# Low halves of every third MLP weight piece formed by a scalar negation and an accumulating DMA, with the readiness bookkeeping for weight pieces reworked

A Trainium2 kernel in raw Bass, reviewed for correctness before it was run.

## The reference

~~~python
import jax, jax.numpy as jnp
from jax import lax
import numpy as np
import math
D_MODEL = 2048
BATCH = 1
SEQ = 256
DEPTH = 1
CHUNK = 64
Q_BLOCK = 128
N_MIXERS = 3
RMS_EPS = 1e-6
SB_HEADS = 16
SB_HEAD_DIM = D_MODEL // SB_HEADS
HG_HEADS = 16
HG_KEY_DIM = D_MODEL // HG_HEADS
HG_VAL_DIM = D_MODEL // HG_HEADS
HG_WIDTH = HG_HEADS * HG_KEY_DIM
MLA_HEADS = 16
MLA_NOPE = 128
MLA_ROPE = 64
MLA_V = 128
MLA_Q_RANK = 768
MLA_KV_RANK = 512
ROPE_THETA = 10000.0
D_FF = 4 * D_MODEL
def _n_layers_of(m):
    return len(range(m, DEPTH, N_MIXERS))
def rms_norm(x, g):
    xf = x.astype(jnp.float32)
    y = xf * lax.rsqrt(jnp.mean(xf * xf, axis=-1, keepdims=True) + RMS_EPS)
    return (y * g.astype(jnp.float32)).astype(x.dtype)
def _sweep_query_blocks(block_fn, queries):
    B, S = queries[0].shape[:2]
    nb = S // Q_BLOCK
    blocked = tuple(a.reshape(B, nb, Q_BLOCK, *a.shape[2:]).swapaxes(0, 1) for a in queries)
    starts = jnp.arange(nb, dtype=jnp.int32) * Q_BLOCK
    out = lax.map(lambda xs: block_fn(xs[0], *xs[1]), (starts, blocked))
    return out.swapaxes(0, 1).reshape(B, S, *out.shape[3:])
def stick_breaking_mixer(h, w_qkv, w_o):
    B, S, _ = h.shape
    qkv = h @ w_qkv
    q, k, v = [a.reshape(B, S, SB_HEADS, SB_HEAD_DIM) for a in jnp.split(qkv, 3, axis=-1)]
    key_idx = jnp.arange(S)
    scale = SB_HEAD_DIM ** -0.5
    def block(q0, qb):
        z = jnp.einsum('bqhd,bkhd->bhqk', qb, k).astype(jnp.float32) * scale
        t = q0 + jnp.arange(Q_BLOCK)
        mask = key_idx[None, :] < t[:, None]
        log_one_minus = jnp.where(mask, -jax.nn.softplus(z), 0.0)
        after = lax.cumsum(log_one_minus, axis=3, reverse=True) - log_one_minus
        A = jnp.where(mask, jnp.exp(jax.nn.log_sigmoid(z) + after), 0.0)
        return jnp.einsum('bhqk,bkhd->bqhd', A.astype(v.dtype), v)
    o = _sweep_query_blocks(block, (q,))
    return o.reshape(B, S, SB_HEADS * SB_HEAD_DIM) @ w_o
def hgrn2_mixer(h, w_in, g_norm, w_o, lb):
    B, S, _ = h.shape
    N = S // CHUNK
    proj = h @ w_in
    q, fz, i, g = jnp.split(proj, [HG_WIDTH, 2 * HG_WIDTH, 2 * HG_WIDTH + HG_HEADS * HG_VAL_DIM], axis=-1)
    fz = fz.astype(jnp.float32)
    log_f = jnp.logaddexp(jnp.log(lb), jnp.log1p(-lb) + jax.nn.log_sigmoid(fz))
    k = (1.0 - lb) * jax.nn.sigmoid(-fz)
    def to_chunks(a, d):
        return a.astype(jnp.float32).reshape(B, N, CHUNK, HG_HEADS, d).transpose(1, 0, 3, 2, 4)
    xs = (to_chunks(q, HG_KEY_DIM), to_chunks(k, HG_KEY_DIM),
          to_chunks(i, HG_VAL_DIM), to_chunks(log_f, HG_KEY_DIM))
    causal = jnp.tril(jnp.ones((CHUNK, CHUNK), dtype=bool))[None, None, :, :, None]
    def step(state, chunk):
        qc, kc, vc, lfc = chunk
        b = jnp.cumsum(lfc, axis=2)
        b_last = b[:, :, -1:, :]
        o_inter = jnp.einsum('bhtc,bhcv->bhtv', qc * jnp.exp(b), state)
        diff = jnp.where(causal, b[:, :, :, None, :] - b[:, :, None, :, :], -jnp.inf)
        scores = jnp.einsum('bhtc,bhsc,bhtsc->bhts', qc, kc, jnp.exp(diff))
        o_intra = jnp.einsum('bhts,bhsv->bhtv', scores, vc)
        new_state = (jnp.exp(b_last[:, :, 0, :])[..., None] * state
                     + jnp.einsum('bhsc,bhsv->bhcv', kc * jnp.exp(b_last - b), vc))
        return new_state, o_inter + o_intra
    state0 = jnp.zeros((B, HG_HEADS, HG_KEY_DIM, HG_VAL_DIM), jnp.float32)
    _, o = lax.scan(step, state0, xs)
    o = o.transpose(1, 0, 3, 2, 4).reshape(B, S, HG_HEADS, HG_VAL_DIM)
    o = o * lax.rsqrt(jnp.mean(o * o, axis=-1, keepdims=True) + RMS_EPS) * g_norm.astype(jnp.float32)
    o = o.reshape(B, S, HG_HEADS * HG_VAL_DIM) * jax.nn.silu(g.astype(jnp.float32))
    return o.astype(h.dtype) @ w_o
def _rope_cos_sin(positions):
    inv_freq = ROPE_THETA ** (-jnp.arange(0, MLA_ROPE, 2, dtype=jnp.float32) / MLA_ROPE)
    ang = positions.astype(jnp.float32)[..., None] * inv_freq
    return jnp.cos(ang), jnp.sin(ang)
def _apply_rope(x, cos, sin):
    x1, x2 = jnp.split(x.astype(jnp.float32), 2, axis=-1)
    return jnp.concatenate([x1 * cos - x2 * sin, x1 * sin + x2 * cos], axis=-1).astype(x.dtype)
def mla_mixer(h, positions, w_dkv, q_norm, kv_norm, w_uq, w_ukv, w_o):
    B, S, _ = h.shape
    c_q, c_kv, k_pe = jnp.split(h @ w_dkv, [MLA_Q_RANK, MLA_Q_RANK + MLA_KV_RANK], axis=-1)
    c_q = rms_norm(c_q, q_norm)
    c_kv = rms_norm(c_kv, kv_norm)
    q = (c_q @ w_uq).reshape(B, S, MLA_HEADS, MLA_NOPE + MLA_ROPE)
    q_nope, q_pe = q[..., :MLA_NOPE], q[..., MLA_NOPE:]
    kv = (c_kv @ w_ukv).reshape(B, S, MLA_HEADS, MLA_NOPE + MLA_V)
    k_nope, v = kv[..., :MLA_NOPE], kv[..., MLA_NOPE:]
    cos, sin = _rope_cos_sin(positions)
    q_pe = _apply_rope(q_pe, cos[:, :, None, :], sin[:, :, None, :])
    k_pe = _apply_rope(k_pe, cos, sin)
    key_chunk = jnp.arange(S) // CHUNK
    scale = (MLA_NOPE + MLA_ROPE) ** -0.5
    def block(q0, qn, qp):
        s = (jnp.einsum('bqhd,bkhd->bhqk', qn, k_nope)
             + jnp.einsum('bqhr,bkr->bhqk', qp, k_pe)).astype(jnp.float32) * scale
        q_chunk = (q0 + jnp.arange(Q_BLOCK)) // CHUNK
        mask = key_chunk[None, :] <= q_chunk[:, None]
        p = jax.nn.softmax(jnp.where(mask, s, -jnp.inf), axis=-1)
        return jnp.einsum('bhqk,bkhd->bqhd', p.astype(v.dtype), v)
    o = _sweep_query_blocks(block, (q_nope, q_pe))
    return o.reshape(B, S, MLA_HEADS * MLA_V) @ w_o
def sq_relu_mlp(h, w1, w2):
    return jnp.square(jax.nn.relu(h @ w1)) @ w2
def first_inputs(seed: int = 0) -> dict:
    key = jax.random.key(seed)
    ks = jax.random.split(key, 20)
    n_sb, n_hg, n_mla = _n_layers_of(0), _n_layers_of(1), _n_layers_of(2)
    def w(k, shape, fan_in):
        return jax.random.normal(k, shape, jnp.float32) * (fan_in ** -0.5)
    def gain(k, shape):
        return 1.0 + 0.02 * jax.random.normal(k, shape, jnp.float32)
    return {
        "x": jax.random.normal(ks[0], (BATCH, SEQ, D_MODEL), jnp.float32),
        "positions": jnp.broadcast_to(jnp.arange(SEQ, dtype=jnp.int32), (BATCH, SEQ)),
        "norm_mix": gain(ks[1], (DEPTH, D_MODEL)),
        "norm_mlp": gain(ks[2], (DEPTH, D_MODEL)),
        "final_norm": gain(ks[3], (D_MODEL,)),
        "sb_w_qkv": w(ks[4], (n_sb, D_MODEL, 3 * SB_HEADS * SB_HEAD_DIM), D_MODEL),
        "sb_w_o": w(ks[5], (n_sb, SB_HEADS * SB_HEAD_DIM, D_MODEL), SB_HEADS * SB_HEAD_DIM),
        "hg_w_in": w(ks[6], (n_hg, D_MODEL, 3 * HG_WIDTH + HG_HEADS * HG_VAL_DIM), D_MODEL),
        "hg_lb_logits": 0.5 * jax.random.normal(ks[7], (DEPTH, HG_WIDTH), jnp.float32),
        "hg_g_norm": gain(ks[8], (n_hg, HG_VAL_DIM)),
        "hg_w_o": w(ks[9], (n_hg, HG_HEADS * HG_VAL_DIM, D_MODEL), HG_HEADS * HG_VAL_DIM),
        "mla_w_dkv": w(ks[10], (n_mla, D_MODEL, MLA_Q_RANK + MLA_KV_RANK + MLA_ROPE), D_MODEL),
        "mla_q_norm": gain(ks[11], (n_mla, MLA_Q_RANK)),
        "mla_kv_norm": gain(ks[12], (n_mla, MLA_KV_RANK)),
        "mla_w_uq": w(ks[13], (n_mla, MLA_Q_RANK, MLA_HEADS * (MLA_NOPE + MLA_ROPE)), MLA_Q_RANK),
        "mla_w_ukv": w(ks[14], (n_mla, MLA_KV_RANK, MLA_HEADS * (MLA_NOPE + MLA_V)), MLA_KV_RANK),
        "mla_w_o": w(ks[15], (n_mla, MLA_HEADS * MLA_V, D_MODEL), MLA_HEADS * MLA_V),
        "mlp_w1": w(ks[16], (DEPTH, D_MODEL, D_FF), D_MODEL),
        "mlp_w2": w(ks[17], (DEPTH, D_FF, D_MODEL), D_FF),
    }
def first_block(x, positions, norm_mix, norm_mlp, final_norm, sb_w_qkv, sb_w_o, hg_w_in,
              hg_lb_logits, hg_g_norm, hg_w_o, mla_w_dkv, mla_q_norm, mla_kv_norm,
              mla_w_uq, mla_w_ukv, mla_w_o, mlp_w1, mlp_w2):
    p_lb = jax.nn.softmax(hg_lb_logits.astype(jnp.float32), axis=0)
    lb_all = jnp.cumsum(p_lb, axis=0) - p_lb[0]
    h = x
    for i in range(DEPTH):
        m, j = i % N_MIXERS, i // N_MIXERS
        a = rms_norm(h, norm_mix[i])
        if m == 0:
            y = stick_breaking_mixer(a, sb_w_qkv[j], sb_w_o[j])
        elif m == 1:
            y = hgrn2_mixer(a, hg_w_in[j], hg_g_norm[j], hg_w_o[j], lb_all[i])
        else:
            y = mla_mixer(a, positions, mla_w_dkv[j], mla_q_norm[j], mla_kv_norm[j],
                          mla_w_uq[j], mla_w_ukv[j], mla_w_o[j])
        h = h + y
        h = h + sq_relu_mlp(rms_norm(h, norm_mlp[i]), mlp_w1[i], mlp_w2[i])
    return rms_norm(h, final_norm)
LEFT_CHUNKS = 8
BAND = LEFT_CHUNKS + 1
MIX_WIDTH = D_MODEL
ATTN_WIDTH = MIX_WIDTH // 2
POOL_WIDTH = MIX_WIDTH - ATTN_WIDTH
HEAD_DIM = 128
N_HEADS = ATTN_WIDTH // HEAD_DIM
REL_CLIP = 128
POOL_WINDOWS = (2, 4, 8, 16)
N_POOL_GROUPS = len(POOL_WINDOWS)
POOL_GROUP = POOL_WIDTH // N_POOL_GROUPS
IN_WIDTH = 3 * ATTN_WIDTH + POOL_WIDTH
D_FF_2 = 5632
CONV_WIDTH = 3
NORM_EPS = 1e-6
def rms_norm_2(x, g):
    xf = x.astype(jnp.float32)
    y = xf * lax.rsqrt(jnp.mean(xf * xf, axis=-1, keepdims=True) + NORM_EPS)
    return (y * g.astype(jnp.float32)).astype(x.dtype)
def _band_bias_index():
    q_pos = np.arange(CHUNK) + LEFT_CHUNKS * CHUNK
    k_pos = np.arange(BAND * CHUNK)
    rel = np.clip(q_pos[:, None] - k_pos[None, :], -REL_CLIP, REL_CLIP)
    return (rel + REL_CLIP).astype(np.int32)
def chunked_attention(q, k, v, rel_bias):
    B, S, H, Dh = q.shape
    N = S // CHUNK
    qc = q.reshape(B, N, CHUNK, H, Dh)
    pad = ((0, 0), (LEFT_CHUNKS * CHUNK, 0), (0, 0), (0, 0))
    kc = jnp.pad(k, pad).reshape(B, N + LEFT_CHUNKS, CHUNK, H, Dh)
    vc = jnp.pad(v, pad).reshape(B, N + LEFT_CHUNKS, CHUNK, H, Dh)
    scale = 1.0 / math.sqrt(Dh)
    scores = jnp.concatenate(
        [jnp.einsum('bnqhd,bnkhd->bnhqk', qc, kc[:, j:j + N],
                    preferred_element_type=jnp.float32) for j in range(BAND)],
        axis=-1) * scale
    bias = rel_bias.astype(jnp.float32)[:, _band_bias_index()]
    scores = scores + bias[None, None]
    key_chunk = np.repeat(np.arange(BAND), CHUNK)
    valid = (jnp.arange(N)[:, None] + key_chunk[None, :]) >= LEFT_CHUNKS
    scores = jnp.where(valid[None, :, None, None, :], scores, jnp.float32(-1e30))
    probs = jax.nn.softmax(scores, axis=-1).astype(v.dtype)
    out = 0.0
    for j in range(BAND):
        out = out + jnp.einsum('bnhqk,bnkhd->bnqhd',
                               probs[..., j * CHUNK:(j + 1) * CHUNK], vc[:, j:j + N])
    return out.reshape(B, S, H, Dh)
def multiscale_pool(u, pool_w, pool_scale):
    B, S, _ = u.shape
    uf = u.astype(jnp.float32)
    cs = jnp.cumsum(uf, axis=1)
    pos_count = jnp.arange(1, S + 1, dtype=jnp.float32)
    groups = []
    for g, w in enumerate(POOL_WINDOWS):
        sl = slice(g * POOL_GROUP, (g + 1) * POOL_GROUP)
        csg = cs[..., sl]
        shifted = jnp.pad(csg, ((0, 0), (w, 0), (0, 0)))[:, :S]
        count = jnp.minimum(pos_count, jnp.float32(w))[None, :, None]
        groups.append((csg - shifted) / count - uf[..., sl])
    pooled = jnp.stack(groups, axis=2).astype(u.dtype)
    mixed = jnp.einsum('bsgc,gcd->bsgd', pooled, pool_w).reshape(B, S, POOL_WIDTH)
    return mixed * pool_scale
def causal_dwconv(u, conv_w, conv_b):
    S = u.shape[1]
    up = jnp.pad(u, ((0, 0), (CONV_WIDTH - 1, 0), (0, 0)))
    out = conv_b
    for t in range(CONV_WIDTH):
        out = out + up[:, t:t + S] * conv_w[t]
    return out
def second_inputs(seed: int = 0) -> dict:
    key = jax.random.key(seed)
    ks = jax.random.split(key, 16)
    f32 = jnp.float32
    nrm = lambda k, shape, s: jax.random.normal(k, shape, f32) * s
    gain = lambda k, n: 1.0 + 0.02 * jax.random.normal(k, (DEPTH, n), f32)
    return {
        "x": nrm(ks[0], (BATCH, SEQ, D_MODEL), 1.0),
        "pre_mix_g": gain(ks[1], D_MODEL),
        "w_in": nrm(ks[2], (DEPTH, D_MODEL, IN_WIDTH), D_MODEL ** -0.5),
        "rel_bias": nrm(ks[3], (DEPTH, N_HEADS, 2 * REL_CLIP + 1), 0.1),
        "pool_w": nrm(ks[4], (DEPTH, N_POOL_GROUPS, POOL_GROUP, POOL_GROUP), POOL_GROUP ** -0.5),
        "pool_scale": gain(ks[5], POOL_WIDTH),
        "w_o": nrm(ks[6], (DEPTH, MIX_WIDTH, D_MODEL), MIX_WIDTH ** -0.5),
        "post_mix_g": gain(ks[7], D_MODEL),
        "pre_ffn_g": gain(ks[8], D_MODEL),
        "w_up": nrm(ks[9], (DEPTH, D_MODEL, 2 * D_FF_2), D_MODEL ** -0.5),
        "conv_w": nrm(ks[10], (DEPTH, CONV_WIDTH, 2 * D_FF_2), CONV_WIDTH ** -0.5),
        "conv_b": nrm(ks[11], (DEPTH, 2 * D_FF_2), 0.01),
        "w_down": nrm(ks[12], (DEPTH, D_FF_2, D_MODEL), D_FF_2 ** -0.5),
        "post_ffn_g": gain(ks[13], D_MODEL),
    }
def second_block(x, pre_mix_g, w_in, rel_bias, pool_w, pool_scale, w_o, post_mix_g,
              pre_ffn_g, w_up, conv_w, conv_b, w_down, post_ffn_g):
    B, S, _ = x.shape
    for l in range(DEPTH):
        h = rms_norm_2(x, pre_mix_g[l])
        z = h @ w_in[l]
        q = z[..., :ATTN_WIDTH].reshape(B, S, N_HEADS, HEAD_DIM)
        k = z[..., ATTN_WIDTH:2 * ATTN_WIDTH].reshape(B, S, N_HEADS, HEAD_DIM)
        v = z[..., 2 * ATTN_WIDTH:3 * ATTN_WIDTH].reshape(B, S, N_HEADS, HEAD_DIM)
        u = z[..., 3 * ATTN_WIDTH:]
        a = chunked_attention(q, k, v, rel_bias[l]).reshape(B, S, ATTN_WIDTH)
        p = multiscale_pool(u, pool_w[l], pool_scale[l])
        m = jnp.concatenate([a, p], axis=-1) @ w_o[l]
        x = x + rms_norm_2(m, post_mix_g[l])
        h = rms_norm_2(x, pre_ffn_g[l])
        up = causal_dwconv(h @ w_up[l], conv_w[l], conv_b[l])
        y = (jax.nn.gelu(up[..., :D_FF_2], approximate=True) * up[..., D_FF_2:]) @ w_down[l]
        x = x + rms_norm_2(y, post_ffn_g[l])
    return x
def setup_inputs(seed=0):
    out = dict(first_inputs(seed))
    for name, value in second_inputs(seed + 1).items():
        if name != "x":
            out[name + "_2"] = value
    return out
def reference(
    x, positions, norm_mix, norm_mlp, final_norm, sb_w_qkv, sb_w_o, hg_w_in, hg_lb_logits,
    hg_g_norm, hg_w_o, mla_w_dkv, mla_q_norm, mla_kv_norm, mla_w_uq, mla_w_ukv, mla_w_o, mlp_w1,
    mlp_w2, pre_mix_g_2, w_in_2, rel_bias_2, pool_w_2, pool_scale_2, w_o_2, post_mix_g_2,
    pre_ffn_g_2, w_up_2, conv_w_2, conv_b_2, w_down_2, post_ffn_g_2,
):
    x = first_block(
        x, positions, norm_mix, norm_mlp, final_norm, sb_w_qkv, sb_w_o, hg_w_in, hg_lb_logits,
        hg_g_norm, hg_w_o, mla_w_dkv, mla_q_norm, mla_kv_norm, mla_w_uq, mla_w_ukv, mla_w_o,
        mlp_w1, mlp_w2,
    )
    return second_block(
        x, pre_mix_g_2, w_in_2, rel_bias_2, pool_w_2, pool_scale_2, w_o_2, post_mix_g_2,
        pre_ffn_g_2, w_up_2, conv_w_2, conv_b_2, w_down_2, post_ffn_g_2,
    )
_drawn_inputs = setup_inputs
def setup_inputs(seed=0):
    import zlib
    import numpy as np
    out = dict(_drawn_inputs(seed))
    spreads = {}
    factors = {'norm_mix': 3.372,
     'norm_mlp': 2.848,
     'pre_mix_g_2': 3.315,
     'rel_bias_2': 4.647,
     'pool_scale_2': 3.78,
     'post_mix_g_2': 3.456,
     'pre_ffn_g_2': 3.311,
     'conv_b_2': 6.974,
     'post_ffn_g_2': 4.804}
    for name, (base, spread) in spreads.items():
        noise = np.random.default_rng([zlib.crc32(name.encode()), seed]).standard_normal(out[name].shape)
        drawn = base * np.exp(spread * noise) if base else spread * noise
        out[name] = __import__('jax').numpy.asarray(drawn.astype(out[name].dtype))
    for name, factor in factors.items():
        out[name] = (out[name] * factor).astype(out[name].dtype)
    return out
~~~

## The kernel before

This version passed the check below.

Parts that the change does not touch are left out, as marked.

~~~python
import concourse.bass as bass
from concourse import mybir
from contextlib import ExitStack
F32 = mybir.dt.float32
F32R = mybir.dt.float32r
ALU = mybir.AluOpType
ACT = mybir.ActivationFunctionType
MAX_X = mybir.AxisListType.X
KT = 16
TOK = 256
STRIP = 512
NRAW = 6
NW = 5
LEAD = NW - 1
HELD = 4
EPS = 1e-6
QSCALE = 128.0 ** -0.5
WINDOWS = (2, 4, 8, 16)
BLOCKS = ((0, 0), (0, 1), (1, 1))
SPANS = ((slice(0, 128), 0), (slice(128, 384), 4))
ALL8 = tuple(range(8))
class Plan:
# ... lines 23 to 26 left out
    def done(self, name, by=1):
# ... lines 28 to 30 left out
        return self.sems[name], self.count[name]
    def step(self, kind, **kw):
        self.steps.append(dict(kind=kind, **kw))
        return self.steps[-1]
# ... lines 35 to 39 left out
def plan_program(sem):
# ... lines 41 to 58 left out
    def first_tiles(a, b):
        for j in range(a, b):
            hi, lo = done("tile_hi"), done("tile_lo")
            step("gain_tile", j=j, gain="mix", need=[tx[j // 4], gain], hi=hi, lo=lo)
            tile_hl[j] = lo
    def strip(w, col, ks, mov, tiles, evac, kind="T", koff=0):
        first = len(p.pieces)
        for n, kp in enumerate(ks):
# ... lines 67 to 69 left out
        return first
    def squares(n, buf, need, odd=None):
        name = (odd or "T1") if n % 2 else "E"
        sq, half = done("sq_squared"), done("sq_halved")
# ... lines 74 to 78 left out
        st["total"] = total
    def rms(name, col, times=None):
        s = side_set()
        total, mean, root = done("rms_total"), done("rms_mean"), done("rms_root")
# ... lines 83 to 91 left out
    def spread(name, row):
# ... lines 93 to 96 left out
        st[name] = copied
    def r_job(name, col, row, times=None):
        def f():
            rms(name, col, times)
            after(p.at + 1, lambda: spread(name, row), ahead=True)
        return f
    def common(s, k, need=()):
# ... lines 104 to 106 left out
        return summed, kw
    def evac_qk(which, g, scale, r, rname):
        def f(s, k):
            summed, kw = common(s, k, free["T1"])
# ... lines 111 to 172 left out
    for g in range(4):
        after(first["v", g] + 1, sb_scores(g))
        after(first["v", g] + 8, sb_weights(g))
        after(first["v", g] + 12, values(g, 1))
    def evac_residual(s4, gain_name=None, more=None):
        def f(s, k):
            low, high = done("res_added"), done("res_added")
# ... lines 180 to 232 left out
    def evac_pool(u):
        def f(s, k):
            summed, kw = common(s, k, free["T1"])
            step("sum", **kw)
            def windows():
# ... lines 238 to 244 left out
                later(2 if u == 0 else 5, lambda: means(last))
            def means(last):
                m = [(done("mean_tail"), done("mean_head"), done("mean_head")) for j in range(2)]
                h = [(done("pool_hi"), done("pool_lo")) for j in range(2)]
# ... lines 249 to 281 left out
    def sm_scores(g):
        def f():
# ... lines 284 to 288 left out
            def less_max():
                top, neg = done("sm_max", 2), done("sm_max")
                step("sm_max", need=b1, top=top, neg=neg)
                later(1, lambda: exps(neg))
            def exps(neg):
                ex = done("sm_exp", 8)
                step("sm_exp", need=neg, done=ex)
# ... lines 296 to 353 left out
    def evac_conv(j, which, t0):
        def f(s, k):
# ... lines 356 to 376 left out
            def gated(c):
                if not which:
                    st["gelu"] = done("gelu")
                    step("gelu", need=c, done=st["gelu"])
# ... lines 381 to 389 left out
                later(1, halves)
            later(0 if "r6" in st else 2, scaled)
        return f
    outs = [0]
    def evac_y(c, s4):
        def f(s, k):
            if c == 0:
                d = [done("y_kept") for t in range(2)]
                step("y_first", s4=s4, set=s, mm=k, done=d)
                free[f"set{s}"] = [d[1]]
                return
            for t in range(2):
                y, q = done("y_summed"), done("y_squared")
                g = done("y_gained") if s4 < 3 else done("y_gained_last")
                kw = dict(t=t, s4=s4, set=s, mm=k[t], t0_free=list(free["T0"]), y=y, q=q, g=g, g_row=st["g_row"])
                free["T0"] = [q]
                st["yg", t, s4] = g
                if s4 < 3:
                    step("y_sum", **kw)
                    free[f"set{s}"] = [y]
                    continue
                total, mean, root = done("row_total"), done("rms_mean"), done("rms_root")
                rec, sq2, prod, r = done("rms_rec"), done("rms_rec"), done("rms_rec"), done("rms_r")
                parts = []
                for b in (0, 2, 3, 1):
                    parts.append((b, st["yg", t, b], done("out_scaled") if b == 1 else None, done("out_made_pool" if b == 1 else
                                                                                                     "out_made_dve")))
                    outs[0] += 16
                step("y_last", total=total, mean=mean, root=root, rec=rec, sq2=sq2, prod=prod, r=r, parts=parts, x3n=st["x3n"],
                     staged=(lo_sem, len(p.pieces)), **kw)
        return f
    def turn_x3(c):
        def f():
            s = side_set()
            mm, copied = done("x3_mm"), done("x3_copied", 2)
            step("turn_x3", c=c, set=s, need=list(free[f"set{s}"]), ident=ident, mm=mm, copied=copied)
            free[f"set{s}"] = [copied]
            st["x3n"] = copied
        return f
    def gain_rows():
        st["g_row"] = done("gain_rows", 16)
        step("gain_rows", need=(mm_sem, p.at + 1), done=st["g_row"])
    at = 0
    for c, n in enumerate((6, 5)):
        for j in range(n):
            for which in range(2):
                i = strip("w_up_2", which * 5632 + (at + j) * STRIP, ALL8, "aHL", tile_hl, evac_conv(at + j, which, 4 * j))
                if at + j + which == 0:
                    after(i + 8, r_job("r6", "b", "r_b"))
        for s4 in range(4):
            i = strip("w_down_2", s4 * STRIP, tuple(range(2 * at, 2 * (at + n))), "hid2", hid_tiles, evac_y(c, s4), kind="N",
                      koff=2 * at)
            if c == 1 and s4 == 0:
                after(i + 1, gain_rows)
                after(i + 6, turn_x3(0))
                after(i + 8, turn_x3(1))
                after(i + 12, lambda: step("ready_sqrt", need=None))
        at += n
    N = len(p.pieces)
    raw = [done(f"raw{i}", 0)[0] for i in range(NRAW)]
    hi_sem, lo_sem, mm_sem, row0_sem = (done(n, 0)[0] for n in ("w_hi", "w_lo", "mm", "mm_row0"))
    p.raw, p.hi, p.lo, p.mm, p.row0, p.N = raw, hi_sem, lo_sem, mm_sem, row0_sem, N
    def load(i):
        if i < N:
            step("load", i=i, need=(lo_sem, i - NRAW + 1) if i >= NRAW else None, done=raw[i % NRAW])
    def split(i):
        if i < N:
            step("split", i=i, loaded=(raw[i % NRAW], 16 * (i // NRAW + 1)), used=(mm_sem, i - NW + 1) if i >= NW else None,
                 hi=(hi_sem, i + 1), lo=(lo_sem, i + 1))
            load(i + NRAW)
    load(0)
    for i in range(1, NRAW):
        if i < 4:
            step("load_x", c=i, done=tx[i])
        load(i)
    step("load_conv", done=conv_in)
    st["in2"] = done("gains_in2")
    step("gains_in2", need=gain, done=st["in2"])
    first_tiles(0, 2)
    split(0)
    first_tiles(2, 4)
    split(1)
    for c in range(1, 4):
        after(c - 1, lambda c=c: first_tiles(4 * c, 4 * c + 4), ahead=True)
    counts = done("counts", 8)
    step("counts", done=counts)
    n_split, held = 2, []
    seen_tiles = {}
    rows0 = 0
    for i in range(N):
        q = p.pieces[i]
        p.at = i
        while n_split <= (i + LEAD if i > 2 else i + 1):
            split(n_split)
            n_split += 1
        need = []
        if q["first"]:
            now[0] = 1 - now[0]
            need += free[f"set{now[0]}"]
        for j in range(q["kt"], q["kt"] + q["shape"]):
            tok = q["tiles"][j]
            if seen_tiles.get(tok[0].name, 0) < tok[1]:
                seen_tiles[tok[0].name] = tok[1]
                need.append(tok)
        q["set"], q["n"] = now[0], i
        if i < N - HELD:
            step("products", i=i, need=need, lo=(lo_sem, i + 1), rows=(0, 1), row0=q["kind"] == "N" and q["last"])
            k = (mm_sem, i + 1)
            if q["kind"] == "N" and q["last"]:
                rows0 += 1
                k = [(row0_sem, rows0), k]
        else:
            step("products", i=i, need=need, lo=(lo_sem, i + 1), rows=(0,), row0=q["last"])
            held.append(i)
            if q["last"]:
                rows0 += 1
                for n in held:
                    step("products", i=n, need=[], lo=None, rows=(1,), row0=False)
                k = [(row0_sem, rows0), (mm_sem, N)]
        if q["last"]:
            q["evac"](now[0], k)
        for job in p.later_steps.pop(i, ()):
            job()
    for i in sorted(p.later_steps):
        p.at = i
        for job in p.later_steps[i]:
            job()
    p.outs = outs[0]
    return p
def build(nc, A, out):
    with ExitStack() as ctx:
        def sb(name, shape, dt=F32):
            return ctx.enter_context(nc.sbuf_tensor(name, shape, dt))
        xT = sb("xT", [128, KT, TOK])
        QK = sb("QK", [128, 4096])
        raw = sb("raw", [128, NRAW * 1024])
        Wh = sb("Wh", [128, NW, 1024], F32R)
        Wl = sb("Wl", [128, NW, 1024], F32R)
        T0 = sb("T0", [128, 4, TOK])
        T1 = sb("T1", [128, 4, TOK])
# ... lines 530 to 541 left out
        ps = [ctx.enter_context(nc.psum_tensor(f"ps{i}", [128, 4, 512], F32)) for i in range(2)]
        def area(*specs):
            with ExitStack() as phase:
                return [phase.enter_context(nc.sbuf_tensor(n, sh, dt)) for n, sh, dt in specs]
        E_lo, = area(("E_lo", [128, 1536], F32R))
        E = sb("E", [128, 1536])
# ... lines 548 to 569 left out
        D = zs[:, 512:512 + TOK]
# ... lines 571 to 576 left out
        G = {n: gains[:, 16 * j:16 * j + 16] for j, n in enumerate(("mix", "mlp", "final", "pre2", "post2", "ffn"))}
        G["pool"], G["in2"] = gains[:, 96:104], gains[:, 104:120]
        p = plan_program(lambda name: ctx.enter_context(nc.semaphore(name)))
# ... lines 580 to 597 left out
        def sync_program(e):
            made = {}
            sent = 0
            for st in p.steps:
                k = st["kind"]
                if k == "load_x":
                    c = st["c"]
                    src = A["x"][c * 512:(c + 1) * 512, :].rearrange("(t p) q -> p t q", p=128)
                    e.dma_start(xT4(c), src).then_inc(st["done"][0], 16)
                elif k == "load_gains":
                    e.dma_start(gains[:, 0:104], A["gains"]).then_inc(st["done"][0], 16)
                elif k == "load_conv":
                    e.dma_start(conv[:, :, :].rearrange("p j n -> p (j n)"), A["conv"]).then_inc(st["done"][0], 16)
                elif k == "load":
                    i = st["i"]
                    dst = rawv[:, i % NRAW, :].rearrange("p (t n) -> p t n", t=pieces[i]["shape"])
                    if st["need"]:
                        e.wait_ge(*st["need"])
                    e.dma_start(dst, source(pieces[i])).then_inc(st["done"], 16)
                elif k == "y_last":
                    t = st["t"]
# ... lines 619 to 624 left out
        def scalar_program(e):
            def low_copy(st):
                e.wait_ge(*st["mm"])
                for t in st["t0_free"]:
                    e.wait_ge(*t)
                e.activation(T0[:, :, :], ps[st["set"]][:, :, TOK:2 * TOK], ACT.Copy).then_inc(st["copied"][0], 1)
            for st in p.steps:
                k = st["kind"]
                if k == "ready_sqrt":
                    if st["need"]:
                        e.wait_ge(*st["need"])
                    e.activation(rs[:, 20:21], ones[:, 0:1], ACT.Sqrt).then_inc(p.warm, 1)
                elif k == "round_consts":
                    e.wait_ge(*st["tri"])
                    e.activation(tri_r[:, :], tri[:, :], ACT.Copy).then_inc(st["done"][0][0], 1)
                    e.activation(ones_r[:, :], ones[:, :], ACT.Copy).then_inc(st["done"][1][0], 1)
                elif k == "gain_tile":
                    j = st["j"]
                    for t in st["need"]:
                        e.wait_ge(*t)
                    e.activation(aHL[:, j, 0:TOK], xT[:, j, :], ACT.Copy, scale=G[st["gain"]][:, j:j + 1]).then_inc(st["hi"][0], 1)
                elif k == "split":
                    i = st["i"]
                    e.wait_ge(*st["loaded"])
                    if st["used"]:
                        e.wait_ge(*st["used"])
                    e.activation(Wh[:, i % NW, :], rawv[:, i % NRAW, :], ACT.Copy).then_inc(st["hi"][0], 1)
                elif k == "squares":
                    for t in st["need"] + st["free"]:
                        e.wait_ge(*t)
                    e.activation(square_buf[st["buf"]], xT4(st["src"][1]), ACT.Square).then_inc(st["sq"][0], 1)
                elif k == "rms":
                    e.wait_ge(*st["mean"])
                    mean, r, y, h = moments(slice(0, 2))
                    e.activation(r, mean, ACT.Sqrt).then_inc(st["root"][0], 1)
                elif k == "spread":
                    e.wait_ge(*st["turned"])
                    e.activation(rows[st["row"]][:, :], ps[st["set"]][:, 1, 0:TOK], ACT.Copy).then_inc(st["copied"][0], 1)
                elif k == "sum":
                    low_copy(st)
                elif k == "scale_v":
                    col = cols["a" if st["blk"] == 1 else "b"]
                    for t in st["need"]:
                        e.wait_ge(*t)
                    for t in range(2):
                        e.wait_ge(*st["mm"][t])
                        e.activation(vbv[st["blk"]][:, st["g"] % 2, t, :], ps[st["set"]][:, t, :], ACT.Copy,
                                     scale=col[:, t:t + 1]).then_inc(st["done"][0], 1)
                elif k == "sb_scores":
                    e.wait_ge(*st["mm"])
                    for t in st["zs_free"]:
                        e.wait_ge(*t)
                    e.activation(zs[:, :], three(st["set"]), ACT.Copy).then_inc(st["z"][0], 1)
                    for t in st["e_free"]:
                        e.wait_ge(*t)
                    e.activation(E[:, :], three(st["set"]), ACT.Abs).then_inc(st["ab"][0], 1)
                    e.wait_ge(*st["ab"])
                    e.activation(E[:, :], E[:, :], ACT.Exp, scale=-1.0).then_inc(st["ex"][0], 1)
                    e.wait_ge(*st["ex"])
                    e.activation(E[:, :], E[:, :], ACT.Ln, bias=1.0).then_inc(st["ln"][0], 1)
                elif k == "sb_halves":
                    for t in st["need"]:
                        e.wait_ge(*t)
                    e.activation(E_hi[:, st["g"] % 2, :], E[:, :], ACT.Copy).then_inc(st["hi"][0], 1)
                elif k == "sb_weights":
                    dst = A1[:, st["g"] % 2, :, :].rearrange("p h n -> p (h n)")
                    e.wait_ge(*st["diff"])
                    e.activation(dst, dst, ACT.Exp).then_inc(st["ex"][0], 1)
                elif k == "values":
                    g, oHL = st["g"], oHLs[st["blk"]]
                    e.wait_ge(*st["mm"])
                    e.activation(oHL[:, 4 * g:4 * g + 4, 0:TOK], ps[st["set"]][:, :, 0:TOK], ACT.Copy).then_inc(st["hi"][0], 1)
                elif k == "relu":
                    low_copy(st)
                    e.wait_ge(*st["relu"])
                    e.activation(T0[:, :, :], T1[:, :, :], ACT.Square).then_inc(st["sq"][0], 1)
                    e.wait_ge(*st["sq"])
                    e.activation(hid1[:, st["t0"]:st["t0"] + 4, 0:TOK], T0[:, :, :], ACT.Copy).then_inc(st["hi"][0], 1)
                elif k == "load_bias":
                    src = bass.AP(tensor=A["rel_rows"].tensor, offset=1, ap=[[1, 128], [385, 8], [1, 256]])
                    e.wait_ge(*st["need"])
                    e.dma_start(Bt[:, :, :], src).then_inc(st["loaded"][0], 16)
                elif k == "turn_bias":
                    e.wait_ge(*st["mm"])
                    e.activation(vb2[:, :], ps[st["set"]][:, :, :].rearrange("p b n -> p (b n)"),
                                 ACT.Copy).then_inc(st["copied"][0], 1)
                elif k == "means":
                    for j in range(2):
# ... lines 713 to 715 left out
                        e.activation(oHL2[:, 2 * g:2 * g + 2, 0:TOK], buf[:, 2 * j:2 * j + 2, :],
                                     ACT.Copy).then_inc(st["h"][j][0][0], 1)
                elif k == "mix":
                    low_copy(st)
                    e.wait_ge(*st["summed"])
                    for m in range(4):
                        n = 4 * st["j"] + m
                        e.activation(oHL2[:, 8 + n, 0:TOK], T1[:, m, :], ACT.Copy,
                                     scale=G["pool"][:, n:n + 1]).then_inc(st["hl"][m][0][0], 1)
                elif k == "sm_exp":
                    e.wait_ge(*st["need"])
# ... lines 727 to 730 left out
                elif k == "sm_turn":
                    e.wait_ge(*st["mm"])
                    for t in st["a_free"]:
                        e.wait_ge(*t)
                    e.activation(A2[:, st["g"] % 2, :, :], ps[st["set"]][:, :, 0:384], ACT.Copy).then_inc(st["copied"][0], 1)
                elif k == "keep_rows":
                    for t in st["t0_free"]:
# ... lines 738 to 746 left out
                elif k == "mixed_tiles":
                    for n, i in enumerate((0, 2)):
                        for a in range(2):
                            j = st["j0"] + i + a
                            res, hi = st["groups"][n][a]
                            e.wait_ge(*res)
                            e.activation(aHL[:, j, 0:TOK], xT[:, j, :], ACT.Copy, scale=G["ffn"][:, j:j + 1]).then_inc(hi[0], 1)
                elif k == "conv_newest":
                    C = E4 if st["which"] else Z4
# ... lines 756 to 764 left out
                elif k == "gate_halves":
                    for t in st["need"]:
                        e.wait_ge(*t)
                    e.activation(hid2[:, st["t0"]:st["t0"] + 4, 0:TOK], E4, ACT.Copy).then_inc(st["hi"][0], 1)
                elif k == "gain_rows":
                    src = bass.AP(tensor=A["post_ffn_g_2"].tensor, offset=0, ap=[[0, 128], [1, 2048]])
                    e.wait_ge(*st["need"])
                    e.dma_start(g_row[:, :], src).then_inc(st["done"][0], 16)
                elif k == "turn_x3":
                    c = st["c"]
                    e.wait_ge(*st["mm"])
                    for t in range(2):
                        e.activation(x3n[:, t, c * 1024:(c + 1) * 1024],
                                     ps[st["set"]][:, 2 * t:2 * t + 2, :].rearrange("p b n -> p (b n)"),
                                     ACT.Copy).then_inc(st["copied"][0], 1)
                elif k in ("y_sum", "y_last"):
                    t, s4 = st["t"], st["s4"]
# ... lines 782 to 786 left out
                    if k == "y_last":
# ... lines 788 to 790 left out
                        for b, gained, scaled, _ in st["parts"]:
                            if b == 1:
                                cs = slice(b * 512, (b + 1) * 512)
                                e.wait_ge(*st["r"])
                                e.wait_ge(*gained)
                                e.wait_ge(*st["staged"])
                                e.activation(stage[:, t, cs], xn[:, t, cs], ACT.Copy, scale=cols["a"][:, t:t + 1]).then_inc(scaled[0], 1)
        def vector_program(e):
            def low_add(st):
                e.wait_ge(*st["copied"])
                for t in st["t1_free"]:
                    e.wait_ge(*t)
                e.tensor_tensor(T1[:, :, :], ps[st["set"]][:, :, 0:TOK], T0[:, :, :], ALU.add).then_inc(st["summed"][0], 1)
            def newton(st, col, t, sq):
                mean, r, y, h = moments(t)
# ... lines 806 to 811 left out
                e.wait_ge(*st["prod"])
                e.scalar_tensor_tensor(out=col, in0=h, scalar=1.5, in1=y, op0=ALU.add, op1=ALU.mult).then_inc(st["r"][0], 1)
            def diagonal(col, need, st):
                e.wait_ge(*need)
                e.wait_ge(*st["ident"])
                e.tensor_tensor(D.rearrange("p (t q) -> p t q", t=2), ident[:, :].unsqueeze(1).broadcast_to([128, 2, 128]),
                                col.unsqueeze(2).broadcast_to([128, 2, 128]), ALU.mult).then_inc(st["diag"][0], 1)
            for st in p.steps:
                k = st["kind"]
                if k == "gains_in2":
                    e.wait_ge(*st["need"])
                    e.tensor_tensor(gains[:, 104:120], gains[:, 32:48], gains[:, 48:64], ALU.mult).then_inc(st["done"][0], 1)
                elif k == "counts":
                    for g, win in enumerate(WINDOWS):
                        e.memset(ic16[:, g, :], 1.0 / win).then_inc(st["done"][0], 1)
                        e.wait_ge(st["done"][0], g + 1)
                        for t in range(win - 1):
                            m = e.memset(ic16[:, g, t:t + 1], 1.0 / (t + 1))
                    m.then_inc(st["done"][0], 4)
                elif k == "gain_tile":
                    j, gain = st["j"], G[st["gain"]]
                    e.wait_ge(*st["hi"])
                    e.scalar_tensor_tensor(out=aHL[:, j, TOK:2 * TOK], in0=xT[:, j, :], scalar=gain[:, j:j + 1],
                                           in1=aHL[:, j, 0:TOK].bitcast(F32), op0=ALU.mult,
                                           op1=ALU.subtract).then_inc(st["lo"][0], 1)
                elif k == "split":
                    i = st["i"]
                    e.wait_ge(*st["hi"])
                    e.tensor_tensor(Wl[:, i % NW, :], rawv[:, i % NRAW, :], Wh[:, i % NW, :].bitcast(F32),
                                    ALU.subtract).then_inc(st["lo"][0], 1)
                elif k == "rms":
                    mean, r, y, h = moments(slice(0, 2))
                    col = cols[st["col"]]
                    e.wait_ge(*st["total"])
                    e.tensor_scalar(mean, ps[st["set"]][:, 0, 0:2], 1.0 / 2048, EPS, ALU.mult, ALU.add).then_inc(st["mean"][0], 1)
                    newton(st, col, slice(0, 2), st["sq"])
                    if st["rt"]:
                        e.wait_ge(*st["r"])
                        e.tensor_tensor(col, col, cols[st["times"]], ALU.mult).then_inc(st["rt"][0], 1)
                    diagonal(col, st["rt"] or st["r"], st)
                elif k == "sum":
                    low_add(st)
                elif k == "scale_qk":
                    g = st["g"]
                    for t in st["need"]:
                        e.wait_ge(*t)
                    e.scalar_tensor_tensor(out=qk[:, g % 2, st["which"], :, :], in0=T1[:, :, :], scalar=st["scale"],
                                           in1=rows4(st["r"]), op0=ALU.mult, op1=ALU.mult).then_inc(st["done"][0], 1)
                elif k == "sb_scores":
                    e.wait_ge(*st["ln"])
                    e.scalar_tensor_tensor(out=E[:, :], in0=zs[:, :], scalar=0.0, in1=E[:, :], op0=ALU.max,
                                           op1=ALU.add).then_inc(st["soft"][0], 1)
                elif k == "sb_halves":
                    e.wait_ge(*st["hi"])
# ... lines 866 to 877 left out
                elif k == "residual":
                    x4 = xT4(st["s4"])
                    e.wait_ge(*st["mm"])
                    e.tensor_tensor(x4, x4, ps[st["set"]][:, :, TOK:2 * TOK], ALU.add).then_inc(st["low"][0], 1)
                    e.wait_ge(*st["low"])
                    e.tensor_tensor(x4, x4, ps[st["set"]][:, :, 0:TOK], ALU.add).then_inc(st["high"][0], 1)
                elif k == "relu":
                    t0 = st["t0"]
# ... lines 886 to 932 left out
                elif k == "sm_scores":
# ... lines 934 to 937 left out
                    for t in st["zs_free"]:
                        e.wait_ge(*t)
                    e.tensor_tensor(Z3[:, :, 0:128], ps[s][:, :, 0:128], B4[:, :, 128:256], ALU.add).then_inc(st["b0"][0], 1)
                    e.tensor_tensor(Z3[:, :, 128:384], ps[s][:, :, 128:384], B4, ALU.add).then_inc(st["b1"][0], 1)
                elif k == "sm_max":
                    e.wait_ge(*st["need"])
                    for c, at in SPANS:
                        e.tensor_reduce(small[:, at:at + 4], Z3[:, :, c], MAX_X, ALU.max).then_inc(st["top"][0], 1)
                    e.wait_ge(*st["top"])
                    e.tensor_scalar(small[:, 0:8], small[:, 0:8], -1.0, None, ALU.mult).then_inc(st["neg"][0], 1)
                elif k == "sm_over":
                    e.wait_ge(*st["need"])
# ... lines 950 to 960 left out
                elif k == "mixed_norm":
                    mean, r, y, h = moments(slice(0, 2))
                    total = rs[:, 22:24]
                    e.wait_ge(*st["sq"][1])
                    e.tensor_reduce(total, row_sums[:, :, :], MAX_X, ALU.add).then_inc(st["total"][0], 1)
                    e.wait_ge(*st["total"])
                    e.tensor_scalar(mean, total, 1.0 / 2048, EPS, ALU.mult, ALU.add).then_inc(st["mean"][0], 1)
                    e.tensor_copy(xn[:, 1, 3 * STRIP:4 * STRIP], ps[st["set"]][:, 1, :]).then_inc(st["kept"][1][0], 1)
                    newton(st, cols["a"], slice(0, 2), st["sq2"])
# ... lines 970 to 972 left out
                elif k == "mixed_tiles":
                    b0, s = st["b0"], st["set"]
                    for n, i in enumerate((0, 2)):
                        e.wait_ge(*st["turns"][n])
                        for a in range(2):
                            j = st["j0"] + i + a
                            e.scalar_tensor_tensor(out=xT[:, j, :], in0=ps[s][:, b0 + n, a * 256:a * 256 + 256],
                                                   scalar=G["post2"][:, j:j + 1], in1=xT[:, j, :], op0=ALU.mult,
                                                   op1=ALU.add).then_inc(st["groups"][n][a][0][0], 1)
                        for a in range(2):
                            j = st["j0"] + i + a
# ... lines 984 to 987 left out
                elif k == "conv_older":
                    C = E4 if st["which"] else Z4
                    n0 = st["which"] * 44 + 4 * st["j"]
                    for d, marks in ((1, st["d1"]), (2, st["d2"])):
                        for a in range(2):
                            m = st["m0"] + a
                            e.wait_ge(*(st["c"][m] if d == 1 else st["d1"][a]))
                            e.scalar_tensor_tensor(out=C[:, m, d:TOK], in0=T1[:, m, 0:TOK - d],
                                                   scalar=conv[:, 2 - d, n0 + m:n0 + m + 1], in1=C[:, m, d:TOK], op0=ALU.mult,
                                                   op1=ALU.add).then_inc(marks[a][0], 1)
                elif k == "gate_halves":
                    t0 = st["t0"]
# ... lines 1000 to 1007 left out
                elif k in ("y_sum", "y_last"):
                    t, s4 = st["t"], st["s4"]
                    cs = slice(s4 * STRIP, (s4 + 1) * STRIP)
                    e.wait_ge(*st["mm"])
                    e.tensor_tensor(xn[:, t, cs], xn[:, t, cs], ps[st["set"]][:, t, :], ALU.add).then_inc(st["y"][0], 1)
                    if k == "y_last":
                        half = slice(t, t + 1)
                        mean, r, y, h = moments(half)
                        total = rs[:, 22 + t:23 + t]
                        e.wait_ge(*st["q"])
                        e.tensor_reduce(total, row_sums[:, t, :], MAX_X, ALU.add).then_inc(st["total"][0], 1)
                        e.wait_ge(*st["total"])
                        e.tensor_scalar(mean, total, 1.0 / 2048, EPS, ALU.mult, ALU.add).then_inc(st["mean"][0], 1)
                        e.wait_ge(*st["g_row"])
                        e.tensor_tensor(xn[:, t, cs], xn[:, t, cs], g_row[:, cs], ALU.mult).then_inc(st["g"][0], 1)
                        newton(st, cols["a"][:, half], half, st["sq2"])
                        e.wait_ge(*st["r"])
                        e.wait_ge(*st["x3n"])
                        for b, gained, _, made in st["parts"]:
                            if b != 1:
                                bs = slice(b * 512, (b + 1) * 512)
                                e.wait_ge(*gained)
                                e.scalar_tensor_tensor(out=stage[:, t, bs], in0=xn[:, t, bs], scalar=cols["a"][:, half],
                                                       in1=x3n[:, t, bs], op0=ALU.mult, op1=ALU.add).then_inc(made[0], 1)
        def pool_program(e):
            def keep_past(buf, done):
                for b in (0, 2):
                    v = buf[:, b * 512:(b + 1) * 512].rearrange("p (h q) -> p h q", h=4)
                    e.affine_select(out=v, in_=v, compare_op=ALU.is_gt, fill=0.0, base=0, pattern=[[0, 4], [1, 128]],
                                    channel_multiplier=-1).then_inc(done[0], 1)
            for st in p.steps:
                k = st["kind"]
                if k == "consts":
                    e.memset(ident[:, :], 0.0).then_inc(st["set"][0][0], 1)
                    e.memset(tri[:, :], 1.0).then_inc(st["set"][1][0], 1)
                    e.memset(ones[:, :], 1.0).then_inc(st["set"][2][0], 1)
                    e.wait_ge(*st["set"][0])
                    e.affine_select(out=ident[:, :], in_=ident[:, :], compare_op=ALU.not_equal, fill=1.0, base=0,
                                    pattern=[[-1, 128]], channel_multiplier=1).then_inc(st["cut"][0][0], 1)
                    e.wait_ge(*st["set"][1])
                    e.affine_select(out=tri[:, :], in_=tri[:, :], compare_op=ALU.is_ge, fill=0.0, base=0,
                                    pattern=[[-1, 128]], channel_multiplier=1).then_inc(st["cut"][1][0], 1)
                elif k == "squares":
                    B = square_buf[st["buf"]]
                    e.wait_ge(*st["sq"])
                    e.tensor_tensor(B[:, 0:2, :], B[:, 0:2, :], B[:, 2:4, :], ALU.add).then_inc(st["half"][0], 1)
                    e.wait_ge(*st["half"])
                    if st["n"] == 0:
                        for t in st["zs_free"]:
                            e.wait_ge(*t)
                        e.tensor_tensor(Z4[:, 0, :], B[:, 0, :], B[:, 1, :], ALU.add).then_inc(st["total"][0], 1)
                    else:
                        e.tensor_tensor(B[:, 0, :], B[:, 0, :], B[:, 1, :], ALU.add).then_inc(st["quart"][0], 1)
                        e.wait_ge(*st["quart"])
                        e.wait_ge(*st["before"])
                        e.tensor_tensor(Z4[:, 0, :], Z4[:, 0, :], B[:, 0, :], ALU.add).then_inc(st["total"][0], 1)
                elif k == "sb_scores":
                    e.wait_ge(*st["soft"])
# ... lines 1066 to 1075 left out
                elif k == "windows":
# ... lines 1077 to 1083 left out
                    for i, (added, copied) in enumerate(st["rounds"]):
# ... lines 1085 to 1087 left out
                        e.tensor_tensor(dst[:, a:4, sh:TOK], src[:, a:4, sh:TOK], src[:, a:4, 0:TOK - sh],
                                        ALU.add).then_inc(added[0], 1)
                        e.tensor_copy(dst[:, a:4, 0:sh], src[:, a:4, 0:sh]).then_inc(copied[0], 1)
                        e.wait_ge(*added)
                        e.wait_ge(*copied)
# ... lines 1093 to 1106 left out
                elif k == "y_last":
                    t = st["t"]
                    for b, _, scaled, made in st["parts"]:
                        if b == 1:
                            cs = slice(b * 512, (b + 1) * 512)
                            e.wait_ge(*scaled)
                            e.wait_ge(*st["x3n"])
                            e.tensor_tensor(stage[:, t, cs], stage[:, t, cs], x3n[:, t, cs], ALU.add).then_inc(made[0], 1)
        def tensor_program(e):
            def mm(o, l, r, start, stop):
# ... lines 1117 to 1148 left out
            for st in p.steps:
                k = st["kind"]
                if k == "products":
                    q = pieces[st["i"]]
                    P = ps[q["set"]]
# ... lines 1154 to 1161 left out
                    else:
                        for row in st["rows"]:
                            m = row_products(q, row, P)
                            if row == 0 and st["row0"]:
                                m.then_inc(p.row0, 1)
                            if row == 1:
                                m.then_inc(p.mm, 1)
                elif k == "rms":
                    P = ps[st["set"]]
# ... lines 1171 to 1259 left out
        p.out = ctx.enter_context(nc.semaphore("s_out"))
        p.warm = ctx.enter_context(nc.semaphore("s_table_ready"))
# ... lines 1262 to 1277 left out
_INS = ["sb_w_qkv", "sb_w_o", "mlp_w1", "mlp_w2", "w_in_2", "pool_w_2", "w_o_2", "w_up_2", "w_down_2", "post_ffn_g_2"]
_GAINS = ["norm_mix", "norm_mlp", "final_norm", "pre_mix_g_2", "post_mix_g_2", "pre_ffn_g_2", "pool_scale_2"]
def kernel(**inputs):
# ... lines 1281 to 1293 left out
    for name, a in arrays.items():
        feed[f"in_{name}_dram"] = a
        args[name] = nc.dram_tensor(f"in_{name}_dram", a.shape, _mybir.dt.from_np(a.dtype), kind="ExternalInput").ap()
    out = nc.dram_tensor("out_0_dram", (1, 256, 2048), F32, kind="ExternalOutput").ap()
# ... lines 1298 to 1301 left out
~~~

## The change

Each weight piece is split into a rounded float32r high half and a low residual, and the residual costs one vector subtraction per piece. For every third piece of `mlp_w1` and `mlp_w2`, the change moves that subtraction off the vector engine. The scalar engine writes the negated rounded weights into `Wl`, and a DMA from the GpSimd queue adds the raw weights on top, which leaves raw minus high. A table `low[i]` records which semaphore and count mark piece `i` ready, and the loads, the products and the output staging all wait through it.

~~~diff
--- before.py
+++ after.py
@@ -415,9 +415,9 @@
                     parts.append((b, st["yg", t, b], done("out_scaled") if b == 1 else None, done("out_made_pool" if b == 1 else
                                                                                                      "out_made_dve")))
                     outs[0] += 16
                 step("y_last", total=total, mean=mean, root=root, rec=rec, sq2=sq2, prod=prod, r=r, parts=parts, x3n=st["x3n"],
-                     staged=(lo_sem, len(p.pieces)), **kw)
+                     staged=low[len(p.pieces) - 1], **kw)
         return f
     def turn_x3(c):
         def f():
             s = side_set()
@@ -450,13 +450,18 @@
     hi_sem, lo_sem, mm_sem, row0_sem = (done(n, 0)[0] for n in ("w_hi", "w_lo", "mm", "mm_row0"))
     p.raw, p.hi, p.lo, p.mm, p.row0, p.N = raw, hi_sem, lo_sem, mm_sem, row0_sem, N
     def load(i):
         if i < N:
-            step("load", i=i, need=(lo_sem, i - NRAW + 1) if i >= NRAW else None, done=raw[i % NRAW])
+            step("load", i=i, need=low[i - NRAW] if i >= NRAW else None, done=raw[i % NRAW])
+    low = {}
+    def by_dma(i):
+        return p.pieces[i]["src"][0] in ("mlp_w1", "mlp_w2") and i % 3 == 0
     def split(i):
         if i < N:
+            neg = done("w_negated") if by_dma(i) else None
+            low[i] = done("w_summed_by_dma", 16) if by_dma(i) else done("w_lo")
             step("split", i=i, loaded=(raw[i % NRAW], 16 * (i // NRAW + 1)), used=(mm_sem, i - NW + 1) if i >= NW else None,
-                 hi=(hi_sem, i + 1), lo=(lo_sem, i + 1))
+                 hi=(hi_sem, i + 1), neg=neg, lo=low[i])
             load(i + NRAW)
     load(0)
     for i in range(1, NRAW):
         if i < 4:
@@ -492,15 +497,15 @@
                 seen_tiles[tok[0].name] = tok[1]
                 need.append(tok)
         q["set"], q["n"] = now[0], i
         if i < N - HELD:
-            step("products", i=i, need=need, lo=(lo_sem, i + 1), rows=(0, 1), row0=q["kind"] == "N" and q["last"])
+            step("products", i=i, need=need, lo=low[i], rows=(0, 1), row0=q["kind"] == "N" and q["last"])
             k = (mm_sem, i + 1)
             if q["kind"] == "N" and q["last"]:
                 rows0 += 1
                 k = [(row0_sem, rows0), k]
         else:
-            step("products", i=i, need=need, lo=(lo_sem, i + 1), rows=(0,), row0=q["last"])
+            step("products", i=i, need=need, lo=low[i], rows=(0,), row0=q["last"])
             held.append(i)
             if q["last"]:
                 rows0 += 1
                 for n in held:
@@ -648,8 +653,10 @@
                     e.wait_ge(*st["loaded"])
                     if st["used"]:
                         e.wait_ge(*st["used"])
                     e.activation(Wh[:, i % NW, :], rawv[:, i % NRAW, :], ACT.Copy).then_inc(st["hi"][0], 1)
+                    if st["neg"]:
+                        e.activation(Wl[:, i % NW, :], rawv[:, i % NRAW, :], ACT.Copy, scale=-1.0).then_inc(st["neg"][0], 1)
                 elif k == "squares":
                     for t in st["need"] + st["free"]:
                         e.wait_ge(*t)
                     e.activation(square_buf[st["buf"]], xT4(st["src"][1]), ACT.Square).then_inc(st["sq"][0], 1)
@@ -833,9 +840,9 @@
                     e.wait_ge(*st["hi"])
                     e.scalar_tensor_tensor(out=aHL[:, j, TOK:2 * TOK], in0=xT[:, j, :], scalar=gain[:, j:j + 1],
                                            in1=aHL[:, j, 0:TOK].bitcast(F32), op0=ALU.mult,
                                            op1=ALU.subtract).then_inc(st["lo"][0], 1)
-                elif k == "split":
+                elif k == "split" and not st["neg"]:
                     i = st["i"]
                     e.wait_ge(*st["hi"])
                     e.tensor_tensor(Wl[:, i % NW, :], rawv[:, i % NRAW, :], Wh[:, i % NW, :].bitcast(F32),
                                     ALU.subtract).then_inc(st["lo"][0], 1)
@@ -1036,9 +1043,13 @@
                     e.affine_select(out=v, in_=v, compare_op=ALU.is_gt, fill=0.0, base=0, pattern=[[0, 4], [1, 128]],
                                     channel_multiplier=-1).then_inc(done[0], 1)
             for st in p.steps:
                 k = st["kind"]
-                if k == "consts":
+                if k == "split" and st["neg"]:
+                    i = st["i"]
+                    e.wait_ge(*st["neg"])
+                    e.dma_start(Wl[:, i % NW, :].bitcast(F32), rawv[:, i % NRAW, :], accum_op=ALU.add).then_inc(st["lo"][0], 16)
+                elif k == "consts":
                     e.memset(ident[:, :], 0.0).then_inc(st["set"][0][0], 1)
                     e.memset(tri[:, :], 1.0).then_inc(st["set"][1][0], 1)
                     e.memset(ones[:, :], 1.0).then_inc(st["set"][2][0], 1)
                     e.wait_ge(*st["set"][0])
~~~

## The check

The check is the build for the chip, then a run in the instruction-level simulator with its race detector on. The run must end, and the outputs must be finite and agree with the reference within bounds. The ways it can end:

A. it passes
B. a data race: two accesses to the same memory (SBUF, PSUM or DRAM) that nothing orders, a PSUM bank conflict among them
C. a semaphore race: a wait that different increments can meet, or an increment or clear that is not ordered with a wait and can change what the wait sees
D. deadlock or hang: instructions wait on each other for ever, whether the build finds the cycle, the simulator stops, or the run times out
E. NaN or inf turns up in an output or on the way
F. wrong values: finite, but they differ from the reference by more than the check allows
G. a read of memory that was never written or still holds another tile's data, or an access out of bounds
H. the build refuses the kernel: no space, an operand or instruction that the hardware rules do not allow, or a check of the builder such as low-precision accumulation
I. the chip stops the program with an error

## The review, before the run

**Semaphore of the accumulating DMAs (least trusted).** Every DMA split takes `low[i] = done("w_summed_by_dma", 16)`. One semaphore therefore serves the whole stream, with waits at 16, 32, 48 and so on. This is sound only if DMA `i` has landed before DMA `i+3` is issued.

- Pool issues DMA `i+3` after `e.wait_ge(*st["neg"])`. The scalar engine negates after `loaded` and `used=(mm_sem, i - NW + 1)`.
- For index `i+3` and `NW = 5`, `used` asks for `mm >= i-1`, so pieces up to `i-2` are multiplied. Piece `i` is not covered.
- `loaded` for `i+3` goes back to `low[i-3]`, which is the previous DMA piece and not this one.
- `split(i+3)` is emitted before `products(i-1)`, so no scalar evacuation ahead of it depends on piece `i`.
- Pool never waits for its own DMA.

DMAs `i` and `i+3` can therefore be in flight together. If piece `i` owns count 16c, the PE's wait for 16c, and SP's wait before `load(i+6)`, can be met partly by increments of DMA c+1. The Trainium skill's page on DMA says that DMAs of one queue do not complete in order, and it asks for one semaphore per in-flight slot.

The rest of the kernel keeps that rule. There are six `raw{i}` semaphores and one `tx[c]` per x chunk. The output DMAs appear to share `s_out` only for a final total. In simulated time three pieces probably separate the two DMAs, but a detector that reasons by ordering finds none.

**Rounding of `Wl` for float32r products.** The DMA writes `Wl[:, i % NW, :].bitcast(F32)`, while the products read `Wl` as F32R. Until now the visible writers of `Wl` produced F32R. The kernel also copies 0/1 constants into `tri_r` and `ones_r`, and gives `E_lo` its own F32R tensor. That care hints at a builder check on producers of F32R operands, which an F32 DMA write might fail. No shown line proves such a check.

**Accumulating DMA legality.** It is issued from GpSimd, where the skill's DMA page places accumulation. Both sides are F32 `[128, 1024]` with contiguous rows, so no cast occurs.

**Data ordering on `Wl` and `Wh`.** The scalar engine writes `Wh`, then `Wl`, and increments `w_negated`. Pool waits for it, and the PE waits for `low[i]`. The next writer of the slot is split `i+5`, which waits for `mm >= i+1`. This is safe provided the completion count is trustworthy.

**Reuse of `raw`.** `load(i+6)` waits for `low[i]`, which follows both scalar reads and the DMA read. This has the same proviso.

**Counts.** `w_lo` now counts only vector splits, through `done("w_lo")` in split order, and the vector engine skips exactly the steps with `neg`. `w_hi` still rises once per piece, so `hi=(hi_sem, i + 1)` holds. `low` is created before `load(0)`, and `low[i - NRAW]` exists whenever it is used.

**Staging.** `low[len(p.pieces) - 1]` belongs to a `w_down_2` piece, so it is a vector count. Through `used`, that split follows every MLP product.

**Deadlock.** Pool's new wait depends only on the scalar half of the same step. That half needs earlier loads and products `i-5`, which are emitted earlier. No cycle was found.

**Numerics.** Rounding `-raw` gives `-Wh`, because rounding is symmetric in sign. Adding `raw` gives the exact residual, which is small enough that the missing final rounding should not matter. Nothing is read unwritten, because the negation fills the whole slot.

Chances: A 0.28, B 0.05, C 0.38, D 0.01, E 0.01, F 0.02, G 0.01, H 0.23, I 0.01.

Forecast: C

## The result

The version failed with a semaphore race.

~~~text
SemaphoreRace: Pool (I-7463) increments semaphore 153:s_w_summed_by_dma from 16 to 32 and is not ordered after SP (I-323)'s wait for it >= 16, which can be met by Pool (I-7454) (incremented it to 16) and also by this update: on hardware the wait may pass after either.
~~~

## The repair

A later version passed the same check. Against the failing version:

~~~diff
--- before.py
+++ after.py
@@ -452,19 +452,19 @@
     def load(i):
         if i < N:
             step("load", i=i, need=low[i - NRAW] if i >= NRAW else None, done=raw[i % NRAW])
     low = {}
     def by_dma(i):
         return p.pieces[i]["src"][0] in ("mlp_w1", "mlp_w2") and i % 3 == 0
     def split(i):
         if i < N:
             neg = done("w_negated") if by_dma(i) else None
-            low[i] = done("w_summed_by_dma", 16) if by_dma(i) else done("w_lo")
+            low[i] = done(f"w_summed{i % NW}", 16) if by_dma(i) else done("w_lo")
             step("split", i=i, loaded=(raw[i % NRAW], 16 * (i // NRAW + 1)), used=(mm_sem, i - NW + 1) if i >= NW else None,
                  hi=(hi_sem, i + 1), neg=neg, lo=low[i])
             load(i + NRAW)
     load(0)
     for i in range(1, NRAW):
         if i < 4:
             step("load_x", c=i, done=tx[i])
         load(i)
     step("load_conv", done=conv_in)
~~~

## Why

**The fault.** The line `low[i] = done("w_summed_by_dma", 16) if by_dma(i) else done("w_lo")` puts every accumulating DMA on one semaphore. Call the first DMA piece a. The next DMA pieces are a+3, a+6 and so on, because `by_dma` takes `i % 3 == 0` within the two MLP weights. DMA a owns count 16 and DMA a+3 takes the semaphore from 16 to 32. Those are the values in the message.

**The wait.** `step("load", i=i, need=low[i - NRAW] if i >= NRAW else None, ...)` with `NRAW = 6` makes SP wait for `>= 16` before it issues load a+6. That wait must mean that DMA a has finished reading raw slot a % 6. It is sound only if DMA a has landed before any later increment of the semaphore can happen.

**What holds DMA a+3 back.** Pool issues it after `e.wait_ge(*st["neg"])`, so the question is what precedes the scalar negation of piece a+3.

- `loaded` needs load a+3. In SP's queue that load stands before the wait, which precedes load a+6.
- `used=(mm_sem, i - NW + 1)` with `NW = 5` asks for `mm >= a-1`, so only pieces up to a-2 need be multiplied.
- Pool never waits for its own DMA.

Nothing therefore places the increment to 32 after SP's wait for 16 or after DMA a has landed. The message says this: the wait "can be met by Pool (I-7454) (incremented it to 16) and also by this update". PE's wait for the same token before `products` of piece a has the same weakness, because `mm >= a-1` does not cover piece a. The message names only SP's wait.

`w_lo` does not share the fault. The vector engine raises it, one instruction after another, in the order of the splits.

**The repair.** It changes one line, to `done(f"w_summed{i % NW}", 16)`. Two DMA pieces share a semaphore only if their indices agree modulo 3 and modulo 5, so they are at least 15 apart.

- SP's wait for low[a] stands before load a+6, and load a+6 stands before load a+15 in SP's queue. The negation of piece a+15 waits for load a+15 to land, so DMA a+15 follows SP's wait.
- PE's wait is covered too. `used` for a+15 asks for `mm >= a+11`, so the products of piece a have finished.

This cures the fault, because each wait now has exactly one DMA that can meet it. The bitcast DMA, the negation on ScalarE and the waits taken through `low` are unchanged in the version that passed, so none of them was at fault.

**How much distance is needed.** By the same reasoning, `used` places the later DMA after PE's wait from a distance of 5 pieces, hence after DMA a has landed, and that serves SP's wait too. Naming by `i % NRAW` would give two semaphores with a distance of 6 and should also do (not run). Naming by `i % NW` would give a distance of 5 if every piece went by DMA: load a+5 precedes SP's wait, but `used` would still hold DMA a+5 back until DMA a has landed (not run). Because 3 and 5 are coprime, the chosen name gives a distance of 15, which covers both waits.

**Not settled.** No run shown tells whether DMAs a and a+3 overlapped in simulated time. The checker reports missing order, not a wrong value.

## On a chip

It could do harm if two of these DMAs are in flight together. The Trainium skill's page "DMA: Bandwidth & Descriptors" says each of 16 engines posts its own increment, and reports stale data measured on trn2 when two DMAs in flight shared one semaphore; here PE could multiply an unfinished `Wl`, or SP could overwrite a raw slot still being read. How often the two would overlap in this kernel is not shown.

## The review in hindsight

The review was right, and its first section holds the cause. The deciding step was to ask what DMA `i+3` waits for and to work out each answer: "`used` asks for `mm >= i-1`, so pieces up to `i-2` are multiplied", "`loaded` for `i+3` goes back to `low[i-3]`", and "Pool never waits for its own DMA." It also named SP's wait before `load(i+6)`, which is the wait in the message. It kept apart what probably happens in time from what is ordered: "a detector that reasons by ordering finds none."

Its second suspicion, a builder check on F32R producers at 0.23, is closed by the repaired version, which keeps the same `.bitcast(F32)` DMA and passes. The review had said that no shown line proved such a check.

## What to carry to other kernels

When work moves from an in-order compute engine to DMAs, a single counting semaphore that was sound before may stop being sound. For each wait, find the next increment of the same semaphore and ask what makes it come after that wait or after the increments that the wait counts, on every engine that waits, the loading queue included. Give each DMA that can be in flight its own semaphore, unless the only wait is for the final total, and check with numbers that the distance between two uses of one semaphore puts the later DMA after the earlier one has landed: here 5 pieces.
